# Convolution layer and attention layer, each followed by a routed 32-expert MLP

A Trainium2 kernel in Tile, and a series of changes to it. Each change is traced through the code, then its result is given.

The kernel runs a convolution layer and an attention layer, and follows each with a top-2 mixture of 32 experts. `route` orders the experts into 32 steps and splits each expert's tokens into full chunks of 128 and a tail. In `experts`, each step is a five-way `Switch`: arms 0 to 3 process a tail of that size class, and arm 4 processes a tail and then the full chunks in `whole`. While one expert is computed, `stage_s` builds a one-hot selection, `stage_a` gathers rows by indirect DMA and `stage_b` transposes them for coming experts. `K.buf` rotates named buffers by a Python counter that `branches` restores before each arm; generated semaphores order accesses to one buffer as the code lists them, so a rotation that is too short replaces data without a race.

## The inputs

The reference program's inputs, by name, type and shape:

~~~text
x: float32 [1, 1024, 1024]
c: float32 [1, 1024]
ctx: float32 [1, 256, 1024]
c_ctx: float32 [1024]
ada_w: float32 [2, 1024, 6144]
ada_b: float32 [2, 6144]
ln1_g: float32 [2, 1024]
ln1_b: float32 [2, 1024]
ln2_g: float32 [2, 1024]
ln2_b: float32 [2, 1024]
conv_w_in: float32 [1, 1024, 2560]
conv_w_out: float32 [1, 1024, 1024]
conv_a_dw_w: float32 [1, 31, 512]
conv_a_dw_b: float32 [1, 512]
conv_a_ln_g: float32 [1, 512]
conv_a_ln_b: float32 [1, 512]
conv_b_dw_w: float32 [1, 3, 512]
attn_w_in: float32 [1, 1024, 2304]
attn_w_out: float32 [1, 1024, 1024]
q_norm_g: float32 [1, 64]
k_norm_g: float32 [1, 64]
na_rel_bias: float32 [1, 8, 15, 31]
router_w1: float32 [2, 1024, 4]
router_b1: float32 [2, 4]
router_w2: float32 [2, 1024, 32]
router_b2: float32 [2, 32]
expert_w_gate: float32 [2, 32, 1024, 512]
expert_w_up: float32 [2, 32, 1024, 512]
expert_w_down: float32 [2, 32, 512, 1024]
~~~

## The kernel

This version passes the check below. Parts that the changes do not touch are left out, as marked.

~~~python
from contextlib import ExitStack
import numpy as np
import concourse.bass as bass
import concourse.tile as tile
from concourse import mybir
F32 = mybir.dt.float32
F32R = mybir.dt.float32r
BF = mybir.dt.bfloat16
I32 = mybir.dt.int32
AF = mybir.ActivationFunctionType
OP = mybir.AluOpType
AX = mybir.AxisListType
ET = mybir.EngineType
PS = bass.MemoryType.PSUM
DR = bass.MemoryType.DRAM
D = 1024
NL, NC = 1024, 256
NT = NL + NC
E = 32
ALPHA = 4.0 ** 0.25
LN_EPS = 1e-5
RMS_EPS = 1e-6
SCALE = 64 ** -0.5
NEG = -1e30
class Ctx:
    def __init__(self, nc, tc):
        self.nc, self.tc, self.bufs, self.sfx = nc, tc, {}, ""
    def buf(self, name, shape, dt, n=2, ps=False):
        if self.sfx and name in ("sel", "gf", "gi_i", "xg", "xT"):
            name, n = name + self.sfx, {"xT": 2, "gf": 2}.get(name, 1)
        if name not in self.bufs:
            pool = self.mps if ps else self.mp
            self.bufs[name] = [0, [pool.tile(list(shape), dt, name=f"{name}{i}") for i in range(n)]]
        b = self.bufs[name]
        b[0] += 1
        return b[1][b[0] % len(b[1])]
    def piece(self):
        t = self.ring[self.ring_i % len(self.ring)]
        self.ring_i += 1
        return t
NFIRST = 2
HEAVY, LIGHT = 7, 3
def step_of_rank():
    steps = list(range(NFIRST))
    rest = list(range(NFIRST, E))
    heavy, light = rest[:HEAVY], rest[HEAVY:]
    order = []
    for h in heavy:
        order += light[:LIGHT] + [h]
        light = light[LIGHT:]
    order = steps + order + light
    inv = [0] * E
    for i, r in enumerate(order):
        inv[r] = i
    return inv
def consts(K):
    nc, p = K.nc, K.cp
    K.iota_f = p.tile([128, 128], F32, name="iota_f")
    nc.gpsimd.iota(K.iota_f, pattern=[[1, 128]], base=0, channel_multiplier=0, allow_small_or_imprecise_dtypes=True)
    jp = p.tile([128, 128], F32, name="jp")
    nc.gpsimd.iota(jp, pattern=[[1, 128]], base=0, channel_multiplier=-1, allow_small_or_imprecise_dtypes=True)
    K.ident = p.tile([128, 128], F32, name="ident")
    nc.vector.tensor_scalar(K.ident, jp, 0.0, None, op0=OP.is_equal)
    K.before = p.tile([128, 128], BF, name="before")
    nc.vector.tensor_scalar(K.before, jp, 0.0, None, op0=OP.is_gt)
    K.ones_b = p.tile([128, 128], BF, name="ones_b")
    nc.vector.memset(K.ones_b, 1.0)
    K.onesf = p.tile([128, 64], F32, name="onesf")
    nc.vector.memset(K.onesf, 1.0)
    K.mean5 = p.tile([128, 128], F32, name="mean5")
    nc.vector.memset(K.mean5, 1.0 / 512.0)
    K.eps = p.tile([128, 2], F32, name="eps")
    nc.vector.memset(K.eps[:, 0:1], LN_EPS)
    nc.vector.memset(K.eps[:, 1:2], RMS_EPS)
    K.pcol = p.tile([128, 1], F32, name="pcol")
    nc.gpsimd.iota(K.pcol, pattern=[[1, 1]], base=0, channel_multiplier=1, allow_small_or_imprecise_dtypes=True)
    K.qcol = p.tile([128, 1], F32, name="qcol")
    K.hcol = p.tile([128, 1], F32, name="hcol")
# ... lines 79 to 82 left out
    for r in (2, 4):
        v = p.tile([128, r, 128 // r], BF, name=f"rep{r}")
# ... lines 85 to 87 left out
    K.thr = p.tile([128, 9], F32, name="thr")
    nc.gpsimd.iota(K.thr, pattern=[[128, 9]], base=128, channel_multiplier=0, allow_small_or_imprecise_dtypes=True)
    K.R = p.tile([128, 10, E, 4], BF, name="R")
# ... lines 91 to 94 left out
    K.dcol = p.tile([128, 1], F32, name="dcol")
    K.order = p.tile([128, E], F32, name="order")
    for r, i in enumerate(step_of_rank()):
        nc.vector.memset(K.order[:, r:r + 1], float(i))
    K.bonus = p.tile([128, E], F32, name="bonus")
    nc.vector.tensor_scalar(K.bonus, K.iota_f[:, 0:E], -1.0, float(E - 1), op0=OP.mult, op1=OP.add)
    for e in range(NFIRST):
        nc.vector.memset(K.bonus[:, e:e + 1], 1e6 * (NFIRST - e))
    K.posm = p.tile([128, 10, E], F32, name="posm")
    K.gates = p.tile([128, 10, 2], F32, name="gates")
    K.meta = p.tile([1, 4 * E], I32, name="meta")
    K.fcnt = p.tile([128, E], F32, name="fcnt")
def ada(K, l, third):
    nc, a = K.nc, K.a
    with K.tc.tile_pool(name="ada", bufs=1) as p, K.tc.tile_pool(name="adaps", bufs=1, space=PS) as pp:
        ab = p.tile([128, 512], F32, name="ab")
# ... lines 111 to 113 left out
        ps = pp.tile([128, 512], F32, name="adp")
# ... lines 115 to 123 left out
        s = p.tile([128, 512], F32, name="ads")
        nc.vector.tensor_tensor(s, ps, ab, op=OP.add)
        if third == 0:
            pt = pp.tile([128, 4, 128], F32, name="adt")
            for i in range(4):
                nc.tensor.transpose(pt[:, i], s[:, 128 * i:128 * i + 128], K.ident)
            K.cols[l] = K.cp.tile([128, 4, 4, 2], F32, name=f"cols{l}")
# ... lines 131 to 137 left out
def col(K, l, m, what, k):
    j, i = divmod(k, 4)
    return K.cols[l][:, i, 2 * what + j, m:m + 1]
def row_bc(K, pool, l, m, what, name):
    t = pool.tile([128, D], F32, name=name)
    K.nc.gpsimd.dma_start(t, K.adad[l, m:m + 1, what * D:what * D + D].partition_broadcast(128))
    return t
def ln_core(K, p, u, n):
    nc = K.nc
    st = p.tile([128, 2, 6], F32, name="ln_st")
    for i in range(2):
        nc.vector.bn_stats(st[:, i], u[:, 512 * i:512 * i + 512])
    mv = p.tile([128, 2], F32, name="ln_mv")
    nc.vector.bn_aggr(mv, st)
    r = p.tile([128, 2], F32, name="ln_r")
    nc.scalar.activation(r[:, 0:1], mv[:, 1:2], AF.Sqrt, bias=K.eps[:, 0:1])
    nc.vector.reciprocal(r[:, 0:1], r[:, 0:1])
    nc.vector.scalar_tensor_tensor(r[:, 1:2], mv[:, 0:1], -1.0, r[:, 0:1], op0=OP.mult, op1=OP.mult)
    nc.scalar.activation(n, u, AF.Identity, bias=r[:, 1:2], scale=r[:, 0:1])
class Post:
    def __init__(K_self, K, l, p, pp):
# ... lines 159 to 161 left out
        s.lg = p.tile([128, 10, 36], F32, name="lg", bufs=1)
        s.rw = p.tile([128, 8, 64], F32, name="rw", bufs=1)
        nc.scalar.dma_start(s.rw, a["rw"][l])
        s.rb = p.tile([128, 36], F32, name="rb", bufs=1)
        nc.scalar.dma_start(s.rb, a["rb"][l])
        s.g = p.tile([128, D], F32, name="ln1g", bufs=1)
        nc.scalar.dma_start(s.g, a["lnp"][l, 0:1].partition_broadcast(128))
        s.b = p.tile([128, D], F32, name="ln1b", bufs=1)
        nc.scalar.dma_start(s.b, a["lnp"][l, 1:2].partition_broadcast(128))
        s.m = None
    def cond(s, m):
        if s.m == m:
            return
        K, p, nc = s.K, s.p, s.K.nc
        s.m = m
        s.g1 = row_bc(K, p, s.l, m, 2, "g1")
        s.sh2 = row_bc(K, p, s.l, m, 3, "sh2")
        s.sc2 = row_bc(K, p, s.l, m, 4, "sc2")
        nc.vector.tensor_scalar(s.sc2, s.sc2, 1.0, None, op0=OP.add)
    def tile(s, t, y, x):
        K, p, pp, nc = s.K, s.p, s.pp, s.K.nc
        v = nc.vector
        u = p.tile([128, D], F32, name="u")
        for o in range(2):
            v.tensor_tensor(u[:, 512 * o:512 * o + 512], y[o], s.g1[:, 512 * o:512 * o + 512], op=OP.mult)
        v.scalar_tensor_tensor(u, x, ALPHA, u, op0=OP.mult, op1=OP.add)
        n = p.tile([128, D], F32, name="n")
        ln_core(K, p, u, n)
        v.tensor_tensor(n, n, s.g, op=OP.mult)
        v.tensor_tensor(n, n, s.b, op=OP.add)
        nc.scalar.dma_start(K.x1d[128 * t:128 * t + 128], n)
        h = p.tile([128, D], F32, name="h2")
        v.tensor_tensor(h, n, s.sc2, op=OP.mult)
        v.tensor_tensor(h, h, s.sh2, op=OP.add)
        nc.scalar.dma_start(K.h2d[128 * t:128 * t + 128], h)
        hT = p.tile([128, 8, 128], F32, name="h2T")
        for i in range(2):
            pt = pp.tile([128, 4, 128], F32, name="ptp")
            for k in range(4):
                c = 128 * (4 * i + k)
                nc.tensor.transpose(pt[:, k], h[:, c:c + 128], K.ident)
            nc.scalar.activation(hT[:, 4 * i:4 * i + 4], pt, AF.Copy)
        pl = pp.tile([128, 128], F32, name="pl")
        for k in range(8):
            nc.tensor.matmul(pl[0:64], s.rw[:, k], hT[:, k], start=(k == 0), stop=(k == 7))
        lt = p.tile([64, 128], F32, name="lt")
        v.tensor_copy(lt, pl[0:64])
        pq = pp.tile([128, 64], F32, name="pq")
        nc.tensor.transpose(pq, lt, K.ident[0:64, 0:64])
        v.tensor_tensor(s.lg[:, t], pq[:, 0:36], s.rb, op=OP.add)
PADA, PADB = 15, 1
LATA, CTXA, WA = 0, NL + 2 * PADA, NL + NC + 2 * PADA
LATB, CTXB, WB = 0, NL + 2 * PADB, NL + NC + 2 * PADB
CH = [(0, 512, 0), (512, 512, 0), (1024, 256, 1)]
def conv_layer(K):
    nc, tc, a = K.nc, K.tc, K.a
    v = nc.vector
    with ExitStack() as st:
        yp = st.enter_context(tc.tile_pool(name="yp", bufs=1))
        yT = yp.tile([128, 8, NT], F32, name="yT")
        with ExitStack() as s1:
            hp = s1.enter_context(tc.tile_pool(name="hp", bufs=1))
            wp = s1.enter_context(tc.tile_pool(name="cw", bufs=2))
            pp = s1.enter_context(tc.tile_pool(name="cps", bufs=1, space=PS))
            hT = hp.tile([128, 8, NT], F32, name="hT")
            for k in range(8):
                x = wp.tile([128, 1340], F32, name="pad", bufs=4)[:, :NT]
                nc.scalar.dma_start(x, a["xT"][:, k])
                for m, (c0, n) in enumerate(((0, NL), (NL, NC))):
                    v.tensor_scalar(hT[:, k, c0:c0 + n], x[:, c0:c0 + n], col(K, 0, m, 1, k), col(K, 0, m, 0, k),
                                    op0=OP.mult, op1=OP.add)
            small = {}
            for nm, n in (("dwa", 124), ("dba", 4), ("lga", 4), ("lba", 4), ("dwb", 12)):
                small[nm] = hp.tile([128, n], F32, name=nm)
                nc.scalar.dma_start(small[nm], a[nm])
            acc = hp.tile([128, 4, WA], F32, name="acc")
            def mm(ps, w, c, c0, n):
                for k in range(8):
                    nc.tensor.matmul(ps[:, :n], w[:, k, 128 * c:128 * c + 128], hT[:, k, c0:c0 + n],
                                     start=(k == 0), stop=(k == 7))
            for g in range(4):
# ... lines 243 to 246 left out
                pad = wp.tile([128, 1340], F32, name="pad", bufs=4)
# ... lines 248 to 250 left out
                for c0, n, m in CH:
                    pv = pp.tile([128, 512], F32, name="pv", bufs=2)
                    pg = pp.tile([128, 512], F32, name="pg", bufs=2)
                    mm(pg, w, 1, c0, n)
                    mm(pv, w, 0, c0, n)
                    sg = wp.tile([128, 512], F32, name="sg")
# ... lines 257 to 260 left out
                if g == 3:
# ... lines 262 to 264 left out
                    for d in range(1, 31):
                        tp = wp.tile([128, WA], F32, name="tap", bufs=1)
# ... lines 267 to 274 left out
            for g in range(4):
# ... lines 276 to 278 left out
                pad = wp.tile([128, 1340], F32, name="pad", bufs=4)
# ... lines 280 to 282 left out
                for c0, n, m in CH:
                    pv = pp.tile([128, 512], F32, name="pv", bufs=2)
                    pg = pp.tile([128, 512], F32, name="pg", bufs=2)
                    mm(pg, w, 1, c0, n)
                    mm(pv, w, 2, c0, n)
                    sg = wp.tile([128, 512], F32, name="sg")
# ... lines 289 to 291 left out
                cb = wp.tile([128, 1340], F32, name="pad", bufs=4)[:, :WB]
# ... lines 293 to 296 left out
                for c0, n, m in CH:
                    pv = pp.tile([128, 512], F32, name="pv", bufs=2)
# ... lines 299 to 301 left out
            for c0, n, m in CH:
                o = c0 if m == 0 else CTXA
                pm = pp.tile([128, 512], F32, name="pm")
                for g in range(4):
                    nc.tensor.matmul(pm[:, :n], K.mean5, acc[:, g, o:o + n], start=(g == 0), stop=(g == 3))
                pw = pp.tile([128, 512], F32, name="pw")
                for g in range(4):
                    v.tensor_tensor(acc[:, g, o:o + n], acc[:, g, o:o + n], pm[:, :n], op=OP.subtract)
                    sq = wp.tile([128, 512], F32, name="sg")
                    nc.scalar.activation(sq[:, :n], acc[:, g, o:o + n], AF.Square)
                    nc.tensor.matmul(pw[:, :n], K.mean5, sq[:, :n], start=(g == 0), stop=(g == 3))
                rs = wp.tile([128, 512], F32, name="rs")
# ... lines 314 to 327 left out
        p = st.enter_context(tc.tile_pool(name="post", bufs=2))
        pp = st.enter_context(tc.tile_pool(name="postps", bufs=1, space=PS))
# ... lines 330 to 332 left out
def mix_out(K, ps, yT, wo, T, xrow, pp, p):
    nc = K.nc
    for t in range(T):
        ps.cond(0 if t < 8 else 1)
        x = p.tile([128, D], F32, name="xres")
# ... lines 338 to 340 left out
        for o in range(2):
            y = pp.tile([128, 512], F32, name=f"py{o}", bufs=2)
# ... lines 343 to 346 left out
        ps.tile(t, ys, x)
def route(K, lg, T, p, pp):
# ... lines 349 to 353 left out
    def tl(shape, name, dt=F32):
        return p.tile(shape, dt, name="r_" + name, bufs=1)
# ... lines 356 to 366 left out
    v.tensor_tensor(x1, x1, K.iota_f[:, None, 0:4].to_broadcast([128, T, 4]), op=OP.add)
    gi = tl([128, T], "gi")
    v.tensor_reduce(gi, x1, axis=AX.X, op=OP.min)
    oh = tl([128, T, 4], "oh")
    v.tensor_tensor(oh, x1, gi[:, :, None].to_broadcast([128, T, 4]), op=OP.is_equal)
    pen = tl([128, T, 4], "pen")
    v.tensor_scalar(pen, oh, 1.0, 1e30, op0=OP.subtract, op1=OP.mult)
# ... lines 374 to 379 left out
    M = tl([128, T, E], "M", BF)
# ... lines 381 to 396 left out
    ps0 = pp.tile([128, T, E], F32, name="pl")
# ... lines 398 to 426 left out
    ps = pp.tile([128, T, E], F32, name="ptp")
    nc.tensor.matmul(ps, K.before, M, start=True, stop=True)
    ps2 = pp.tile([128, T, E], F32, name="pl")
# ... lines 430 to 433 left out
        v.tensor_tensor(run[:, t + 1], run[:, t], ps2[:, t], op=OP.add)
    cnt = run[:, T]
    v.tensor_tensor(posm, run[:, :T], ps, op=OP.add)
    f9 = tl([128, E, 9], "f9")
    v.tensor_tensor(f9, cnt[:, :, None].to_broadcast([128, E, 9]), K.thr[:, None, :].to_broadcast([128, E, 9]),
                    op=OP.is_gt)
    nf = tl([128, E], "nf")
    v.tensor_reduce(nf, f9, axis=AX.X, op=OP.add)
    v.tensor_scalar(K.fcnt, nf, 128.0, None, op0=OP.mult)
    tail = tl([128, E], "tail")
    v.tensor_tensor(tail, cnt, K.fcnt, op=OP.subtract)
    v.tensor_tensor(posm, posm, K.fcnt[:, None, :].to_broadcast([128, T, E]), op=OP.subtract)
    off = tl([128, T, E], "off")
    v.tensor_scalar(off, M, 1.0, 1e5, op0=OP.subtract, op1=OP.mult)
    v.tensor_tensor(posm, posm, off, op=OP.add)
    mt = tl([128, 4, E], "mt")
    v.tensor_scalar(mt[:, 0], tail, 0.0, None, op0=OP.is_gt)
    v.scalar_tensor_tensor(mt[:, 1], tail, 32.0, mt[:, 0], op0=OP.is_gt, op1=OP.add)
    v.scalar_tensor_tensor(mt[:, 2], tail, 64.0, mt[:, 1], op0=OP.is_gt, op1=OP.add)
    v.tensor_scalar(mt[:, 1], nf, 0.0, 4.0, op0=OP.is_gt, op1=OP.mult)
    v.tensor_tensor(mt[:, 0], mt[:, 1], mt[:, 2], op=OP.max)
    v.tensor_tensor(big, step[:, None, :].to_broadcast([128, E, E]), io[:, :, None].to_broadcast([128, E, E]),
                    op=OP.is_equal)
    v.tensor_tensor(big, big, io[:, None, :].to_broadcast([128, E, E]), op=OP.mult)
    v.tensor_reduce(mt[:, 1], big, axis=AX.X, op=OP.add)
    v.tensor_copy(mt[:, 3], nf)
    v.tensor_copy(K.meta, mt[0:1].rearrange("p a e -> p (a e)"))
    g = tl([128, T], "g")
    v.tensor_scalar(g, d, 1.0, None, op0=OP.add)
    v.reciprocal(g, g)
    v.tensor_tensor(gates[:, :, 0], g, pg, op=OP.mult)
    v.tensor_tensor(g, g, d, op=OP.mult)
    v.tensor_tensor(gates[:, :, 1], g, pg, op=OP.mult)
def sel(K, e, T, b=None, dcol=None):
    v = K.nc.vector
    pos = K.posm[:, :T, e]
    if b is not None or dcol is not None:
        pb = K.buf("pb", [128, 10], F32, 2)
        if dcol is not None:
            v.tensor_scalar(pb[:, :T], pos, dcol, None, op0=OP.add)
        else:
            v.tensor_scalar(pb[:, :T], pos, K.fcnt[:, e:e + 1], -128.0 * b, op0=OP.add, op1=OP.add)
        pos = pb[:, :T]
    s = K.buf("sel", [128, 10, 128], BF, 4)
    v.tensor_tensor(s[:, :T], K.iota_f[:, None, :].to_broadcast([128, T, 128]),
                    pos[:, :, None].to_broadcast([128, T, 128]), op=OP.is_equal)
    return s
def gidx(K, s, e, T):
    ps = K.buf("ps_i", [128, 4], F32, 1, True)
    for t in range(T):
        K.nc.tensor.matmul(ps, s[:, t], K.R[:, t, e, :], start=(t == 0), stop=(t == T - 1))
    return ps
def gather(K, e, T, s):
    nc, v = K.nc, K.nc.vector
    ps = gidx(K, s, e, T)
    g = K.buf("gf", [128, 4], F32, 4)
    v.tensor_copy(g, ps)
    gi = K.buf("gi_i", [128, 1], I32, 3)
    v.scalar_tensor_tensor(gi, g[:, 1:2], 128.0, g[:, 0:1], op0=OP.mult, op1=OP.add)
    xg = K.buf("xg", [128, D], F32, 2)
    nc.gpsimd.indirect_dma_start(out=xg, out_offset=None, in_=K.h2d,
                                 in_offset=bass.IndirectOffsetOnAxis(ap=gi[:, :1], axis=0))
    return xg, g
def scat_idx(K, g, T, rep, qc):
    v = K.nc.vector
    a = K.buf("sa", [128, 3], F32, 2)
    si = K.buf("si", [128, 1], I32, 2)
    v.scalar_tensor_tensor(a[:, 0:1], g[:, 1:2], 128.0, g[:, 0:1], op0=OP.mult, op1=OP.add)
    v.scalar_tensor_tensor(a[:, 1:2], g[:, 2:3], float(128 * T), a[:, 0:1], op0=OP.mult, op1=OP.add)
    v.scalar_tensor_tensor(a[:, 2:3], g[:, 3:4], -8192.0, a[:, 1:2], op0=OP.mult, op1=OP.add)
    if rep == 1:
        v.tensor_scalar(si, a[:, 2:3], 8192.0, None, op0=OP.add)
    else:
        v.tensor_scalar(a[:, 0:1], a[:, 2:3], 8192.0, float(rep), op0=OP.add, op1=OP.mult)
        v.tensor_scalar(si, a[:, 0:1], qc, None, op0=OP.add)
    return si
def transp(K, xg):
    nc = K.nc
    pt = K.buf("pt", [128, 8, 128], F32, 1, True)
    for k in range(8):
        nc.tensor.transpose(pt[:, k], xg[:, 128 * k:128 * k + 128], K.ident)
    xT = K.buf("xT", [128, 8, 128], F32, 2)
    nc.scalar.activation(xT[:, 0:4], pt[:, 0:4], AF.Copy)
    nc.vector.tensor_copy(xT[:, 4:8], pt[:, 4:8])
    return xT
def scatter(K, y, si, T, rep):
    n = 2 * 128 * T
    dst = K.ysk[0:n] if rep == 1 else K.ysk[0:n].rearrange("n (r d) -> (n r) d", r=rep)
    K.nc.gpsimd.indirect_dma_start(out=dst, out_offset=bass.IndirectOffsetOnAxis(ap=si[:, :1], axis=0), in_=y,
                                   in_offset=None, bounds_check=n * rep - 1, oob_is_err=False)
def arm(K, cls, xT, w, g, T, fill=None, late=None):
    nc, v = K.nc, K.nc.vector
    if cls:
        nc.scalar.preload_act_table(AF.Silu)
    rep = {0: 0, 1: 4, 2: 2, 3: 1}[cls]
    if cls == 3:
        G = K.buf("psG", [128, 512], F32, 1, True)
        U = K.buf("psU", [128, 512], F32, 1, True)
        for o, out in enumerate((G, U)):
            for k in range(8):
                nc.tensor.matmul(out, xT[:, k], w[k // 4][:, k % 4, 512 * o:512 * o + 512], start=(k == 0), stop=(k == 7))
        W = 512
    elif cls:
        n, W = 128 // rep, 512 // rep
        GU = K.buf("psG", [128, 512], F32, 1, True)[:, :2 * W].rearrange("p (g c) -> p g c", g=2)
        for k in range(8):
            wk = w[k // 4][:, k % 4].rearrange("p (g c) -> p g c", g=2)
            for j in range(rep):
                nc.tensor.matmul(GU[n * j:n * j + n], xT[:, k, 0:n], wk[:, :, W * j:W * j + W], start=(k == 0),
                                 stop=(k == 7))
        G, U = GU[:, 0], GU[:, 1]
    if cls:
        sg = K.buf("sg", [128, 512], F32, 1)
        h = K.buf("h", [128, 512], F32, 1)
        nc.scalar.activation(sg[:, :W], G, AF.Silu)
        v.tensor_tensor(h[:, :W], sg[:, :W], U, op=OP.mult)
    if rep > 1:
        gb = K.buf("gb", [128, 4], BF, 2)
        v.tensor_copy(gb, g)
        pr = K.buf("ps_i", [128, 4], F32, 1, True)
        nc.tensor.matmul(pr, K.rep[rep], gb, start=True, stop=True)
        g = K.buf("gs", [128, 4], F32, 2)
        v.tensor_copy(g, pr)
    if fill:
        fill()
    if cls:
        ph = K.buf("ph", [128, 4, 128], F32, 1, True)
        nch = W // 128
        for c in range(nch):
            nc.tensor.transpose(ph[:, c], h[:, 128 * c:128 * c + 128], K.ident)
        hT = K.buf("hT", [128, 4, 128], F32, 1)
        nc.scalar.activation(hT[:, :nch], ph[:, :nch], AF.Copy)
        si = scat_idx(K, g, T, rep, {1: None, 2: K.hcol, 4: K.qcol}[rep])
    if late:
        late()
    if not cls:
        return
    y = K.buf("y", [128, D], F32, 2)
    if rep == 1:
        for o in range(2):
            Y = K.buf(f"psY{o}", [128, 512], F32, 1, True)
            for c in range(4):
                nc.tensor.matmul(Y, hT[:, c], w[2][:, c, 512 * o:512 * o + 512], start=(c == 0), stop=(c == 3))
            if o:
                nc.scalar.activation(y[:, 512:], Y, AF.Copy)
            else:
                v.tensor_copy(y[:, :512], Y)
        scatter(K, y, si, T, 1)
    else:
        Wd = D // rep
        Y = K.buf("psY0", [128, 512], F32, 1, True)
        for j in range(rep):
            for c in range(nch):
                for q in range(rep):
                    nc.tensor.matmul(Y[n * q:n * q + n, :Wd], hT[:, c, n * j:n * j + n],
                                     w[2][:, j * nch + c, Wd * q:Wd * q + Wd], start=(j == 0 and c == 0),
                                     stop=(j == rep - 1 and c == nch - 1))
        v.tensor_copy(y[:, :Wd], Y[:, :Wd])
        scatter(K, y[:, :Wd], si, T, rep)
def vload(nc, ap, engs, lo, hi):
    return nc.values_load_multi_w_load_instructions(ap, engines=engs, min_val=lo, max_val=hi, bass_reorder=False)[1][0]
NRX = 5
NSTAT = 3
def experts(K, l, T):
    nc, tc = K.nc, K.tc
    A, B, W, SEL = {}, {}, {}, {}
    n_ring = len(K.ring)
    def meta(what, i, engs, lo, hi):
        c = what * E + i
        return vload(nc, K.meta[0:1, c:c + 1], engs, lo, hi)
    def stage_w(p0, p1):
        p = p0
        while p < min(p1, 3 * E):
            i = p // 3
            qs = range(p % 3, min(3, p1 - 3 * i))
            p += len(qs)
            for q in qs:
                W.setdefault(i, []).append(K.piece())
            if i < NFIRST:
                for q in qs:
                    nc.sync.dma_start(W[i][q], K.a["we"][l, i, q])
            else:
                arm_i = meta(0, i, [ET.SP], 0, 4)
                with tc.If(arm_i > 0):
                    e = meta(1, i, [ET.SP], 0, E - 1)
                    src = K.a["we"][l, bass.ds(e, 1)].rearrange("a q p n -> (a q) p n")
                    for q in qs:
                        nc.sync.dma_start(W[i][q], src[q])
    def wk(i):
        return [w.rearrange("p (k n) -> p k n", k=4) for w in W[i]]
    def stage_s(i):
        if i < E:
            SEL[i] = sel(K, i, T)
    def stage_a(i):
        if i < E:
            A[i] = gather(K, i, T, SEL[i])
    def stage_b(i):
        if i < E:
            B[i] = transp(K, A[i][0])
    def branches(it):
        keep = {k: b[0] for k, b in K.bufs.items()}
        for c in it:
            for k in K.bufs:
                K.bufs[k][0] = keep.get(k, 0)
            yield c
    def f_gather(i, b):
        K.sfx = "_f"
        r = gather(K, i, T, sel(K, i, T, b))
        K.sfx = ""
        return r
    def f_transp(xg):
        K.sfx = "_f"
        r = transp(K, xg)
        K.sfx = ""
        return r
    def whole(i, b, xT, g, nf):
        keep = {k: v[0] for k, v in K.bufs.items()}
        with tc.If(nf > b + 1) as cmp:
            if b + 1 < NSTAT:
                xg2, g2 = f_gather(i, b + 1)
                nxt = []
                arm(K, 3, xT, wk(i), g, T, fill=lambda: nxt.append(f_transp(xg2)))
                whole(i, b + 1, nxt[0], g2, nf)
            else:
                arm(K, 3, xT, wk(i), g, T)
                nc.vector.tensor_scalar(K.dcol, K.fcnt[:, i:i + 1], -128.0 * NSTAT, None, op0=OP.add)
                with tc.For_i(NSTAT, nf, 1):
                    K.sfx = "_f"
                    xg2, g2 = gather(K, i, T, sel(K, i, T, None, K.dcol))
                    nc.vector.tensor_scalar(K.dcol, K.dcol, -128.0, None, op0=OP.add)
                    xT2 = transp(K, xg2)
                    K.sfx = ""
                    arm(K, 3, xT2, wk(i), g2, T)
        for k in K.bufs:
            K.bufs[k][0] = keep.get(k, 0)
        with cmp.Else():
            arm(K, 3, xT, wk(i), g, T)
    stage_w(0, n_ring)
    for i in range(3):
        stage_s(i)
    stage_a(0)
    stage_a(1)
    stage_b(0)
    for i in range(E):
        which = meta(0, i, mybir.ALL_ENGINES, 0, 4)
        def fill():
            stage_a(i + 2)
            stage_b(i + 1)
        def late():
            stage_s(i + 3)
        xT, g = B[i], A[i][1]
        for c in branches(tc.Switch(which, 5)):
            if c < 4:
                arm(K, c, xT, wk(i), g, T, fill, late)
            else:
                nf = meta(3, i, mybir.ALL_ENGINES, 0, 9)
                tcl = meta(2, i, mybir.ALL_ENGINES, 0, 3)
                xg2, g2 = f_gather(i, 0)
                nxt = []
                def fill2():
                    fill()
                    nxt.append(f_transp(xg2))
                for cc in branches(tc.Switch(tcl, 4)):
                    if cc:
                        arm(K, cc, xT, wk(i), g, T, fill2, late)
                whole(i, 0, nxt[0], g2, nf)
        stage_w(3 * i + n_ring, 3 * i + 3 + n_ring)
def moe(K, l, T):
    tc = K.tc
    K.bufs = {}
    with tc.tile_pool(name="mp", bufs=1) as K.mp, tc.tile_pool(name="mps", bufs=1, space=PS) as K.mps:
        base = K.ring
        K.ring = base[K.ring_i % len(base):] + base[:K.ring_i % len(base)] + \
            [K.mp.tile([128, 4096], F32, name=f"ringx{i}") for i in range(NRX)]
        K.ring_i = 0
        with tc.manual_schedule():
            experts(K, l, T)
        K.ring, K.ring_i = base, 0
def norm2(K, l, T, out):
    nc, tc, a = K.nc, K.tc, K.a
    v = nc.vector
    with tc.tile_pool(name="n2", bufs=2) as p:
        g = p.tile([128, D], F32, name="ln2g", bufs=1)
        nc.scalar.dma_start(g, a["lnp"][l, 2:3].partition_broadcast(128))
        b = p.tile([128, D], F32, name="ln2b", bufs=1)
        nc.scalar.dma_start(b, a["lnp"][l, 3:4].partition_broadcast(128))
        g2 = [row_bc(K, p, l, m, 5, f"g2_{m}") for m in range(2 if T > 8 else 1)]
        for t in range(T):
            y = p.tile([128, 2, D], F32, name="yy")
            nc.sync.dma_start(y, K.ysk[0:256 * T].rearrange("(k t p) d -> t p k d", k=2, p=128)[t])
            x = p.tile([128, D], F32, name="x1")
            nc.scalar.dma_start(x, K.x1d[128 * t:128 * t + 128])
            s = p.tile([128, D], F32, name="s")
            v.tensor_scalar(s, y[:, 0], K.gates[:, t, 0:1], None, op0=OP.mult)
            v.scalar_tensor_tensor(s, y[:, 1], K.gates[:, t, 1:2], s, op0=OP.mult, op1=OP.add)
            v.tensor_tensor(s, s, g2[0 if t < 8 else 1], op=OP.mult)
            v.scalar_tensor_tensor(s, x, ALPHA, s, op0=OP.mult, op1=OP.add)
            n = p.tile([128, D], F32, name="n")
            ln_core(K, p, s, n)
            v.tensor_tensor(n, n, g, op=OP.mult)
            v.tensor_tensor(n, n, b, op=OP.add)
            nc.scalar.dma_start(out[128 * t:128 * t + 128], n)
def split(K, p, z, n, dup, name):
    nc = K.nc
    r = 2 if dup else 1
    s = p.tile([128, n, 2 * r, 64], F32R, name=name)
    nc.scalar.activation(s[:, :, 0:r], z[:, :, None, :].to_broadcast([128, n, r, 64]), AF.Copy)
    nc.vector.tensor_tensor(s[:, :, r:2 * r], z[:, :, None, :].to_broadcast([128, n, r, 64]),
                            s[:, :, 0:r].bitcast(F32), op=OP.subtract)
    return s
def rms_rope(K, p, z, n, gain, rope):
    nc, v = K.nc, K.nc.vector
    z3 = z.rearrange("p (n d) -> p n d", d=64)
    sq = p.tile([128, 8, 64], F32, name="rr_sq", bufs=1)[:, :n]
    nc.scalar.activation(sq, z3, AF.Square)
    ss = p.tile([128, 8], F32, name="rr_ss")[:, :n]
# ... lines 750 to 752 left out
    q = p.tile([128, 8, 64], F32, name="rr_q", bufs=1)[:, :n]
# ... lines 754 to 758 left out
    o = p.tile([128, 8, 64], F32, name="rr_o", bufs=1)[:, :n]
    w = p.tile([128, 8, 64], F32, name="rr_w", bufs=1)[:, :n]
# ... lines 761 to 770 left out
def attn_layer(K):
    nc, tc, a = K.nc, K.tc, K.a
    v = nc.vector
    with ExitStack() as st:
        with ExitStack() as s1:
            gp = s1.enter_context(tc.tile_pool(name="gq", bufs=1))
            Qs = gp.tile([128, 8, NL], F32R, name="Qs")
            Ks = gp.tile([128, 2, 2, NT], F32R, name="Ks")
            Vc = gp.tile([128, 10, 128], F32, name="Vc")
            with ExitStack() as s2:
                hp = s2.enter_context(tc.tile_pool(name="ah", bufs=1))
                p = s2.enter_context(tc.tile_pool(name="aw", bufs=2))
                pp = s2.enter_context(tc.tile_pool(name="aps", bufs=2, space=PS))
                hT = hp.tile([128, 8, NT], F32, name="ahT")
                rope = hp.tile([128, 8, 2, 64], F32, name="rope")
                nc.scalar.dma_start(rope, a["rope"])
                qkg = hp.tile([128, 2, 64], F32, name="qkg")
                nc.scalar.dma_start(qkg, a["qkg"])
                for t in range(10):
                    m = 0 if t < 8 else 1
                    x = p.tile([128, D], F32, name="x2")
                    nc.scalar.dma_start(x, K.x2d[128 * t:128 * t + 128])
                    for i in range(2):
                        pt = pp.tile([128, 4, 128], F32, name="apt")
# ... lines 795 to 801 left out
                def proj(w, n, t):
                    ps = pp.tile([128, 512], F32, name="apz")
                    for k in range(8):
                        nc.tensor.matmul(ps[:, :n], hT[:, k, 128 * t:128 * t + 128], w[:, k], start=(k == 0),
                                         stop=(k == 7))
                    return ps[:, :n]
                def weights(i, n):
                    w = K.piece()
                    nc.sync.dma_start(w[:, :8 * n], a["wat"][i][:, :8 * n])
                    return w[:, :8 * n].rearrange("p (k n) -> p k n", k=8)
                def to_cols(s, dst, nb):
                    for i0 in range(0, nb, 4):
                        pt = pp.tile([128, 4, 128], F32, name="apt")
                        c = min(4, nb - i0)
                        for i in range(c):
                            nc.tensor.transpose(pt[:, i], s[:, i0 + i].bitcast(F32), K.ident)
                        dst(i0, c, pt[:, :c])
# ... lines 819 to 834 left out
                for i in range(3):
                    w = weights(2 + i, 512)
                    for t in range(8 if i == 0 else 10):
                        z = proj(w, 512, t)
                        zs = p.tile([128, 512], F32, name="zs")
# ... lines 840 to 848 left out
        p = st.enter_context(tc.tile_pool(name="post1", bufs=2))
        pp = st.enter_context(tc.tile_pool(name="postps1", bufs=1, space=PS))
        ps = Post(K, 1, p, pp)
        def oload(t):
            o = p.tile([128, 8, 128], F32, name="ol")
            nc.sync.dma_start(o, K.od[:, :, 128 * t:128 * t + 128].rearrange("c p n -> p c n"))
            return o
        mix_out(K, ps, oload, wo, 8, lambda t: K.x2d[128 * t:128 * t + 128], pp, p)
        route(K, ps.lg, 8, p, pp)
def attend(K, p, pp, Sm, nk, s_scale, PT, j, sums):
    nc, v = K.nc, K.nc.vector
    mx = p.tile([128, 2], F32, name="mx", bufs=4)
    v.tensor_reduce(mx[:, 0:1], Sm, axis=AX.X, op=OP.max)
    v.tensor_scalar(mx[:, 1:2], mx[:, 0:1], -s_scale, None, op0=OP.mult)
    P = p.tile([128, nk], F32, name="P")
    nc.scalar.activation(P, Sm, AF.Exp, bias=mx[:, 1:2], scale=s_scale, accum_out=sums)
    for i0 in range(0, nk // 128, 4):
        c = min(4, nk // 128 - i0)
        pt = pp.tile([128, 4, 128], F32, name="ppt", bufs=1)
# ... lines 868 to 874 left out
def out_pair(K, p, pp, PT, nch, vof, sums, dst):
    nc, v = K.nc, K.nc.vector
    O = pp.tile([128, 2, 128], F32, name="pO", bufs=1)
# ... lines 878 to 880 left out
    rc = p.tile([128, 2], F32, name="rc")
    v.reciprocal(rc, sums)
    dg = p.tile([128, 2, 128], F32, name="dg")
# ... lines 884 to 886 left out
    rb = p.tile([128, 128], F32, name="rb")
    nc.scalar.activation(rb, O[:, 1], AF.Copy)
    o = p.tile([128, 128], F32, name="o_pair")
    v.tensor_tensor(o, O[:, 0], rb, op=OP.mult)
    nc.sync.dma_start(dst, o)
def gqa(K, Qs, Ks, Vc):
    nc, tc = K.nc, K.tc
    with tc.tile_pool(name="ga", bufs=2) as p, tc.tile_pool(name="gps", bufs=2, space=PS) as pp:
        for t in range(8):
            for c in range(4):
                kv = c // 2
                PT = p.tile([128, 2, 10, 128], F32, name="PT")
                sums = p.tile([128, 2], F32, name="sums")
                for j in range(2):
                    h = 2 * c + j
                    S = pp.tile([128, NT], F32, name="S")
# ... lines 903 to 908 left out
def na_rows(t):
    if t < 2:
        return 0, 4
    if t > 5:
        return 4, 4
    return t - 2, 5
def na(K):
    nc, tc, a = K.nc, K.tc, K.a
    v = nc.vector
    with tc.tile_pool(name="nv", bufs=1) as vp, tc.tile_pool(name="na", bufs=2) as p, tc.tile_pool(name="nps", bufs=2, space=PS) as pp:
        Vd = vp.tile([128, 10, 512], F32, name="Vd")
        nc.scalar.dma_start(Vd, K.zd[2].rearrange("(t p) n -> p t n", p=128))
        for c in range(4):
            Q = p.tile([128, 2, NL], F32R, name="nQ", bufs=1)
            Kk = p.tile([128, 2, 2, NT], F32R, name="nK", bufs=1)
            bias = p.tile([128, 2, 1536], F32, name="nb", bufs=1)
            nc.scalar.dma_start(bias, a["nab"][:, 2 * c:2 * c + 2])
            for i in range(2):
                for t in range(8 if i == 0 else 10):
                    z = p.tile([128, 128], F32, name="nz", bufs=3)
# ... lines 929 to 932 left out
                    pt = pp.tile([128, 4, 128], F32, name="ppt", bufs=1)
# ... lines 934 to 937 left out
            for t in range(8):
# ... lines 939 to 944 left out
                PT = p.tile([128, 2, 7, 128], F32, name="nPT")
                sums = p.tile([128, 2], F32, name="sums")
                for j in range(2):
                    S = pp.tile([128, 3, 512], F32, name="nS")
# ... lines 949 to 953 left out
                    SS = p.tile([128, 896], F32, name="SS")
# ... lines 955 to 962 left out
def body(nc, tc, a, out, dbg=None):
    K = Ctx(nc, tc)
    K.a = a
    with ExitStack() as st:
        K.cp = st.enter_context(tc.tile_pool(name="cp", bufs=1))
        rp = st.enter_context(tc.tile_pool(name="ringp", bufs=1))
        dp = st.enter_context(tc.tile_pool(name="dram", bufs=1, space=DR))
        K.ring, K.ring_i = [rp.tile([128, 4096], F32, name=f"ring{i}") for i in range(3)], 0
        def dram(name, shape):
            return dbg[name] if dbg and name in dbg else dp.tile(shape, F32, name=name)
# ... lines 973 to 981 left out
        cc = K.cp.tile([128, 8, 2], F32, name="cc")
        nc.scalar.dma_start(cc, a["cc"])
        K.sT = K.cp.tile([128, 8, 32], F32, name="sT")
# ... lines 985 to 996 left out
def layout(i):
# ... lines 998 to 1000 left out
    r["xr"] = f(xr)
    r["xT"] = f(xr.T.reshape(8, 128, NT).transpose(1, 0, 2))
    r["cc"] = f(np.stack([i["c"][0], i["c_ctx"]], -1).reshape(8, 128, 2).transpose(1, 0, 2))
    r["adaw"] = f(i["ada_w"].reshape(2, 4, 2, 128, 3, 2048).transpose(0, 4, 1, 3, 2, 5)).reshape(2, 3, 4, 128, 4096)
# ... lines 1005 to 1057 left out
def kernel(**inputs):
# ... lines 1059 to 1063 left out
    for name, v in arrays.items():
        feed[f"in_{name}_dram"] = v
        a[name] = nc.dram_tensor(f"in_{name}_dram", v.shape, mybir.dt.from_np(v.dtype), kind="ExternalInput").ap()
    out = nc.dram_tensor("out_0_dram", (NL, D), F32, kind="ExternalOutput").ap()
# ... lines 1068 to 1072 left out
~~~

## The check

Each version is built for the chip and then run in the instruction-level simulator with its race detector on. The run must end, and the outputs must be finite and agree with the reference within bounds. A version can fail by a data race (a PSUM bank conflict among them), a semaphore race, a deadlock, NaN or inf, wrong values, a read of memory that it has not written, or a refusal by the build. The simulator fills memory that was never written with NaN and refuses most reads of bytes that still belong to an earlier tile. Tile gives a tile its slot at its first write; tiles of one tag take their slots in the order in which the code first writes them, while other ready work may be reordered; a deadlock over slots is found when the kernel is built.

## Change 1, to the kernel above

~~~diff
--- before.py
+++ after.py
@@ -27,7 +27,7 @@
         self.nc, self.tc, self.bufs, self.sfx = nc, tc, {}, ""
     def buf(self, name, shape, dt, n=2, ps=False):
         if self.sfx and name in ("sel", "gf", "gi_i", "xg", "xT"):
-            name, n = name + self.sfx, {"xT": 2, "gf": 2}.get(name, 1)
+            name, n = name + self.sfx, {"xT": 2, "gf": 2, "xg": 1, "sel": 1, "gi_i": 2}[name]
         if name not in self.bufs:
             pool = self.mps if ps else self.mp
             self.bufs[name] = [0, [pool.tile(list(shape), dt, name=f"{name}{i}") for i in range(n)]]
@@ -474,7 +474,7 @@
         else:
             v.tensor_scalar(pb[:, :T], pos, K.fcnt[:, e:e + 1], -128.0 * b, op0=OP.add, op1=OP.add)
         pos = pb[:, :T]
-    s = K.buf("sel", [128, 10, 128], BF, 4)
+    s = K.buf("sel", [128, 10, 128], BF, 3)
     v.tensor_tensor(s[:, :T], K.iota_f[:, None, :].to_broadcast([128, T, 128]),
                     pos[:, :, None].to_broadcast([128, T, 128]), op=OP.is_equal)
     return s
@@ -486,18 +486,18 @@
 def gather(K, e, T, s):
     nc, v = K.nc, K.nc.vector
     ps = gidx(K, s, e, T)
-    g = K.buf("gf", [128, 4], F32, 4)
+    g = K.buf("gf", [128, 4], F32, 5)
     v.tensor_copy(g, ps)
-    gi = K.buf("gi_i", [128, 1], I32, 3)
+    gi = K.buf("gi_i", [128, 1], I32, 4)
     v.scalar_tensor_tensor(gi, g[:, 1:2], 128.0, g[:, 0:1], op0=OP.mult, op1=OP.add)
-    xg = K.buf("xg", [128, D], F32, 2)
+    xg = K.buf("xg", [128, D], F32, 3)
     nc.gpsimd.indirect_dma_start(out=xg, out_offset=None, in_=K.h2d,
                                  in_offset=bass.IndirectOffsetOnAxis(ap=gi[:, :1], axis=0))
     return xg, g
 def scat_idx(K, g, T, rep, qc):
     v = K.nc.vector
-    a = K.buf("sa", [128, 3], F32, 2)
-    si = K.buf("si", [128, 1], I32, 2)
+    a = K.buf("sa", [128, 3], F32, 4)
+    si = K.buf("si", [128, 1], I32, 4)
     v.scalar_tensor_tensor(a[:, 0:1], g[:, 1:2], 128.0, g[:, 0:1], op0=OP.mult, op1=OP.add)
     v.scalar_tensor_tensor(a[:, 1:2], g[:, 2:3], float(128 * T), a[:, 0:1], op0=OP.mult, op1=OP.add)
     v.scalar_tensor_tensor(a[:, 2:3], g[:, 3:4], -8192.0, a[:, 1:2], op0=OP.mult, op1=OP.add)
@@ -568,7 +568,7 @@
         late()
     if not cls:
         return
-    y = K.buf("y", [128, D], F32, 2)
+    y = K.buf("y", [128, D], F32, 3)
     if rep == 1:
         for o in range(2):
             Y = K.buf(f"psY{o}", [128, 512], F32, 1, True)
@@ -624,9 +624,13 @@
     def stage_s(i):
         if i < E:
             SEL[i] = sel(K, i, T)
+    heavy = {0} | set(step_of_rank()[NFIRST:NFIRST + HEAVY])
+    F0 = {}
     def stage_a(i):
         if i < E:
             A[i] = gather(K, i, T, SEL[i])
+            if i in heavy:
+                F0[i] = f_gather(i, 0)
     def stage_b(i):
         if i < E:
             B[i] = transp(K, A[i][0])
@@ -636,8 +640,8 @@
             for k in K.bufs:
                 K.bufs[k][0] = keep.get(k, 0)
             yield c
-    def f_gather(i, b):
-        K.sfx = "_f"
+    def f_gather(i, b, sfx="_f"):
+        K.sfx = sfx
         r = gather(K, i, T, sel(K, i, T, b))
         K.sfx = ""
         return r
@@ -671,16 +675,16 @@
     stage_w(0, n_ring)
     for i in range(3):
         stage_s(i)
-    stage_a(0)
-    stage_a(1)
+        stage_a(i)
+    stage_s(3)
     stage_b(0)
     for i in range(E):
         which = meta(0, i, mybir.ALL_ENGINES, 0, 4)
         def fill():
-            stage_a(i + 2)
+            stage_a(i + 3)
             stage_b(i + 1)
         def late():
-            stage_s(i + 3)
+            stage_s(i + 4)
         xT, g = B[i], A[i][1]
         for c in branches(tc.Switch(which, 5)):
             if c < 4:
@@ -688,7 +692,7 @@
             else:
                 nf = meta(3, i, mybir.ALL_ENGINES, 0, 9)
                 tcl = meta(2, i, mybir.ALL_ENGINES, 0, 3)
-                xg2, g2 = f_gather(i, 0)
+                xg2, g2 = F0[i] if i in heavy else f_gather(i, 0)
                 nxt = []
                 def fill2():
                     fill()
~~~

The change gathers rows one expert further ahead, stages each heavy expert's first full chunk early through the `_f` buffers, and resizes several rotations. Two things are to be checked: whether the `xg_f` and `gf_f` buffers named in `F0[i]` are those every `Switch` arm fills and stay intact until used, and whether three `sel` buffers keep each `SEL` until its `stage_a`.

`buf` raises a name's counter and indexes by it. `branches` restores the counters before each arm, so the dictionaries keep what arm 4, traced last, named. `F0[0]` takes count 1 of `gf_f`, and arm 4 of step 1 takes count 2. In step 2, arms 0 to 3 run `stage_a(5)` at count 3, which is `gf_f1`. Arm 4 spends count 3 on `f_gather(2, 0)`, so its `stage_a(5)` takes count 4 and `F0[5]` names `gf_f0`. `xg_f` has one buffer, so there the arms agree.

Step 2 holds rank 9, from `light`, and its tail arm fills `gf_f1`. In step 5, `whole` hands `gf_f0` to `arm`, and `scat_idx` reads `g[:, 1:2]`. No staging for step 5 wrote that buffer on this path; unless an earlier full chunk filled it, as arm 4 of step 1 would, its bytes still belong to an earlier pool's tile.

`SEL[0]` to `SEL[3]` take `sel` buffers 1, 2, 0, 1, each read by `stage_a` before its reuse; in the loop `stage_a(i + 3)` precedes `stage_s(i + 4)`. That place holds; the read of `gf_f0` is refused.

Verdict: it reads memory that it has not written, or goes out of bounds.

Result: the version read memory that it had not written, or went out of bounds.

~~~text
RuntimeError: Attempt to read data for sbuf tensor gf_f0_2309 (id: 294) accessed memory that's potentially conflicting with
  - h2_1994 (line 193, 
~~~

## Change 2, to the kernel above

~~~diff
--- before.py
+++ after.py
@@ -671,8 +671,8 @@
     stage_w(0, n_ring)
     for i in range(3):
         stage_s(i)
-    stage_a(0)
-    stage_a(1)
+        stage_a(i)
+    stage_s(3)
     stage_b(0)
     for i in range(E):
         which = meta(0, i, mybir.ALL_ENGINES, 0, 4)
~~~

The change makes the prologue of `experts` gather three experts and select a fourth before `stage_b(0)`, leaving the loop and buffer counts alone. Two things are to be checked: whether the two `xg` buffers still hold each expert's own rows when `stage_b` transposes them, and whether the four `sel` buffers keep each `SEL` valid until `stage_a` reads it, given the loop's repeated staging.

`gather` takes its rows from `K.buf("xg", [128, D], F32, 2)`, whose counter is raised before indexing. The three prologue calls put `A[0]` in `xg1`, `A[1]` in `xg0` and `A[2]` in `xg1` again. The third gather stands before `stage_b(0)`, so the eight transposes for expert 0 read expert 2's rows. In step 0, `fill` calls `stage_a(2)` once more at count 4, which is `xg0`, over `A[1]`; `stage_b(1)` follows and also reads expert 2's rows.

`SEL[0]` to `SEL[3]` take `sel` buffers 1, 2, 3 and 0. Step 0 reads `SEL[2]` in buffer 3, then `late` stages `SEL[3]` again in buffer 1, and step 1 reads it there. The repeat shifts the rotation by one and overwrites nothing still needed.

The index buffers `gf1` and `gf2` still hold the values of experts 0 and 1. Their tails are scattered to the right rows of `ysk`, so every value is finite, but the products come from expert 2's tokens and the output is wrong.

Verdict: it gives wrong values.

Result: the version gave wrong values.

~~~text
output 0 (1, 1024, 1024): relative error 3.638e-02 (under 2e-2 is asked for); farthest at (0, 961, 51): 0.5936715006828308 for -0.3605234920978546
~~~

## Change 3, to the kernel above

~~~diff
--- before.py
+++ after.py
@@ -27,7 +27,7 @@
         self.nc, self.tc, self.bufs, self.sfx = nc, tc, {}, ""
     def buf(self, name, shape, dt, n=2, ps=False):
         if self.sfx and name in ("sel", "gf", "gi_i", "xg", "xT"):
-            name, n = name + self.sfx, {"xT": 2, "gf": 2}.get(name, 1)
+            name, n = name + self.sfx, {"xT": 2, "gf": 2, "xg": 1, "sel": 1, "gi_i": 2}[name]
         if name not in self.bufs:
             pool = self.mps if ps else self.mp
             self.bufs[name] = [0, [pool.tile(list(shape), dt, name=f"{name}{i}") for i in range(n)]]
@@ -474,7 +474,7 @@
         else:
             v.tensor_scalar(pb[:, :T], pos, K.fcnt[:, e:e + 1], -128.0 * b, op0=OP.add, op1=OP.add)
         pos = pb[:, :T]
-    s = K.buf("sel", [128, 10, 128], BF, 4)
+    s = K.buf("sel", [128, 10, 128], BF, 3)
     v.tensor_tensor(s[:, :T], K.iota_f[:, None, :].to_broadcast([128, T, 128]),
                     pos[:, :, None].to_broadcast([128, T, 128]), op=OP.is_equal)
     return s
@@ -496,8 +496,8 @@
     return xg, g
 def scat_idx(K, g, T, rep, qc):
     v = K.nc.vector
-    a = K.buf("sa", [128, 3], F32, 2)
-    si = K.buf("si", [128, 1], I32, 2)
+    a = K.buf("sa", [128, 3], F32, 4)
+    si = K.buf("si", [128, 1], I32, 4)
     v.scalar_tensor_tensor(a[:, 0:1], g[:, 1:2], 128.0, g[:, 0:1], op0=OP.mult, op1=OP.add)
     v.scalar_tensor_tensor(a[:, 1:2], g[:, 2:3], float(128 * T), a[:, 0:1], op0=OP.mult, op1=OP.add)
     v.scalar_tensor_tensor(a[:, 2:3], g[:, 3:4], -8192.0, a[:, 1:2], op0=OP.mult, op1=OP.add)
@@ -568,7 +568,7 @@
         late()
     if not cls:
         return
-    y = K.buf("y", [128, D], F32, 2)
+    y = K.buf("y", [128, D], F32, 3)
     if rep == 1:
         for o in range(2):
             Y = K.buf(f"psY{o}", [128, 512], F32, 1, True)
@@ -624,9 +624,13 @@
     def stage_s(i):
         if i < E:
             SEL[i] = sel(K, i, T)
+    heavy = {0} | set(step_of_rank()[NFIRST:NFIRST + HEAVY])
+    F0 = {}
     def stage_a(i):
         if i < E:
             A[i] = gather(K, i, T, SEL[i])
+            if i in heavy:
+                F0[i] = f_gather(i, 0, "_h")
     def stage_b(i):
         if i < E:
             B[i] = transp(K, A[i][0])
@@ -636,8 +640,8 @@
             for k in K.bufs:
                 K.bufs[k][0] = keep.get(k, 0)
             yield c
-    def f_gather(i, b):
-        K.sfx = "_f"
+    def f_gather(i, b, sfx="_f"):
+        K.sfx = sfx
         r = gather(K, i, T, sel(K, i, T, b))
         K.sfx = ""
         return r
@@ -671,16 +675,16 @@
     stage_w(0, n_ring)
     for i in range(3):
         stage_s(i)
-    stage_a(0)
-    stage_a(1)
+        stage_a(i)
+    stage_s(3)
     stage_b(0)
     for i in range(E):
         which = meta(0, i, mybir.ALL_ENGINES, 0, 4)
         def fill():
-            stage_a(i + 2)
+            stage_a(i + 3)
             stage_b(i + 1)
         def late():
-            stage_s(i + 3)
+            stage_s(i + 4)
         xT, g = B[i], A[i][1]
         for c in branches(tc.Switch(which, 5)):
             if c < 4:
@@ -688,7 +692,7 @@
             else:
                 nf = meta(3, i, mybir.ALL_ENGINES, 0, 9)
                 tcl = meta(2, i, mybir.ALL_ENGINES, 0, 3)
-                xg2, g2 = f_gather(i, 0)
+                xg2, g2 = F0[i] if i in heavy else f_gather(i, 0)
                 nxt = []
                 def fill2():
                     fill()
~~~

The change gathers one expert further ahead, stages heavy experts' first full chunks in `_h` buffers, and resizes `sel`, `sa`, `si` and `y`. Two things are to be checked: whether four `gf` buffers keep expert `i`'s values until `scat_idx` after `stage_a(i + 3)`, and whether two `xg` buffers keep expert `i + 1`'s rows until `stage_b(i + 1)`.

`stage_a` advances `gf` once per expert, so `A[i]` holds count `i + 1` of four. In step `i`, `fill` runs `stage_a(i + 3)` at count `i + 4`. The difference is 3, so the gather writes another buffer, and `scat_idx` after `fill` reads expert `i`'s own indices. The early full chunks use `gf_h` and do not move this counter.

`xg` has two buffers and the same counts. The prologue puts `A[0]`, `A[1]` and `A[2]` in `xg1`, `xg0` and `xg1`, all before `stage_b(0)`, so expert 0's transposes read expert 2's rows. In step `i`, `stage_a(i + 3)` writes count `i + 4`, and then `stage_b(i + 1)` reads count `i + 2`. The two have the same parity: the buffer was refilled one line earlier, and `B[i + 1]` holds the rows of expert `i + 3`.

This repeats up to step 28, whose `stage_a(31)` is the last gather, so experts 0 to 29 compute their tails on other tokens. The indices in `gf` are right, so finite but wrong values fill `ysk`.

Verdict: it gives wrong values.

Result: the version gave wrong values.

~~~text
output 0 (1, 1024, 1024): relative error 1.083e-01 (under 2e-2 is asked for); farthest at (0, 356, 455): 2.07617449760437 for 0.43659520149230957
~~~

## Change 4, to the kernel above

~~~diff
--- before.py
+++ after.py
@@ -27,7 +27,7 @@
         self.nc, self.tc, self.bufs, self.sfx = nc, tc, {}, ""
     def buf(self, name, shape, dt, n=2, ps=False):
         if self.sfx and name in ("sel", "gf", "gi_i", "xg", "xT"):
-            name, n = name + self.sfx, {"xT": 2, "gf": 2}.get(name, 1)
+            name, n = name + self.sfx, {"xT": 2, "gf": 2, "xg": 1, "sel": 1, "gi_i": 2}[name]
         if name not in self.bufs:
             pool = self.mps if ps else self.mp
             self.bufs[name] = [0, [pool.tile(list(shape), dt, name=f"{name}{i}") for i in range(n)]]
@@ -474,7 +474,7 @@
         else:
             v.tensor_scalar(pb[:, :T], pos, K.fcnt[:, e:e + 1], -128.0 * b, op0=OP.add, op1=OP.add)
         pos = pb[:, :T]
-    s = K.buf("sel", [128, 10, 128], BF, 4)
+    s = K.buf("sel", [128, 10, 128], BF, 3)
     v.tensor_tensor(s[:, :T], K.iota_f[:, None, :].to_broadcast([128, T, 128]),
                     pos[:, :, None].to_broadcast([128, T, 128]), op=OP.is_equal)
     return s
@@ -486,18 +486,18 @@
 def gather(K, e, T, s):
     nc, v = K.nc, K.nc.vector
     ps = gidx(K, s, e, T)
-    g = K.buf("gf", [128, 4], F32, 4)
+    g = K.buf("gf", [128, 4], F32, 5)
     v.tensor_copy(g, ps)
-    gi = K.buf("gi_i", [128, 1], I32, 3)
+    gi = K.buf("gi_i", [128, 1], I32, 4)
     v.scalar_tensor_tensor(gi, g[:, 1:2], 128.0, g[:, 0:1], op0=OP.mult, op1=OP.add)
-    xg = K.buf("xg", [128, D], F32, 2)
+    xg = K.buf("xg", [128, D], F32, 3)
     nc.gpsimd.indirect_dma_start(out=xg, out_offset=None, in_=K.h2d,
                                  in_offset=bass.IndirectOffsetOnAxis(ap=gi[:, :1], axis=0))
     return xg, g
 def scat_idx(K, g, T, rep, qc):
     v = K.nc.vector
-    a = K.buf("sa", [128, 3], F32, 2)
-    si = K.buf("si", [128, 1], I32, 2)
+    a = K.buf("sa", [128, 3], F32, 4)
+    si = K.buf("si", [128, 1], I32, 4)
     v.scalar_tensor_tensor(a[:, 0:1], g[:, 1:2], 128.0, g[:, 0:1], op0=OP.mult, op1=OP.add)
     v.scalar_tensor_tensor(a[:, 1:2], g[:, 2:3], float(128 * T), a[:, 0:1], op0=OP.mult, op1=OP.add)
     v.scalar_tensor_tensor(a[:, 2:3], g[:, 3:4], -8192.0, a[:, 1:2], op0=OP.mult, op1=OP.add)
@@ -568,7 +568,7 @@
         late()
     if not cls:
         return
-    y = K.buf("y", [128, D], F32, 2)
+    y = K.buf("y", [128, D], F32, 3)
     if rep == 1:
         for o in range(2):
             Y = K.buf(f"psY{o}", [128, 512], F32, 1, True)
@@ -624,9 +624,13 @@
     def stage_s(i):
         if i < E:
             SEL[i] = sel(K, i, T)
+    heavy = {0} | set(step_of_rank()[NFIRST:NFIRST + HEAVY])
+    F0 = {}
     def stage_a(i):
         if i < E:
             A[i] = gather(K, i, T, SEL[i])
+            if i in heavy:
+                F0[i] = f_gather(i, 0, "_h")
     def stage_b(i):
         if i < E:
             B[i] = transp(K, A[i][0])
@@ -636,8 +640,8 @@
             for k in K.bufs:
                 K.bufs[k][0] = keep.get(k, 0)
             yield c
-    def f_gather(i, b):
-        K.sfx = "_f"
+    def f_gather(i, b, sfx="_f"):
+        K.sfx = sfx
         r = gather(K, i, T, sel(K, i, T, b))
         K.sfx = ""
         return r
@@ -669,18 +673,18 @@
         with cmp.Else():
             arm(K, 3, xT, wk(i), g, T)
     stage_w(0, n_ring)
+    for i in range(4):
+        stage_s(i)
     for i in range(3):
-        stage_s(i)
-    stage_a(0)
-    stage_a(1)
+        stage_a(i)
     stage_b(0)
     for i in range(E):
         which = meta(0, i, mybir.ALL_ENGINES, 0, 4)
         def fill():
-            stage_a(i + 2)
+            stage_a(i + 3)
             stage_b(i + 1)
         def late():
-            stage_s(i + 3)
+            stage_s(i + 4)
         xT, g = B[i], A[i][1]
         for c in branches(tc.Switch(which, 5)):
             if c < 4:
@@ -688,7 +692,7 @@
             else:
                 nf = meta(3, i, mybir.ALL_ENGINES, 0, 9)
                 tcl = meta(2, i, mybir.ALL_ENGINES, 0, 3)
-                xg2, g2 = f_gather(i, 0)
+                xg2, g2 = F0[i] if i in heavy else f_gather(i, 0)
                 nxt = []
                 def fill2():
                     fill()
~~~

The change gathers one expert further ahead, stages heavy experts' chunks in `_h` buffers, sets `sel` to three buffers, and runs four prologue `stage_s` calls before the gathers. Two things are to be checked: whether `SEL[0]` is intact when `stage_a(0)` reads it, and whether every `Switch` arm leaves a heavy expert's chunk in the `_h` buffers that `F0[i]` names.

`sel` now rotates over three buffers, and the counter is raised before indexing. The four prologue calls of `stage_s` put `SEL[0]` in buffer 1, `SEL[1]` in 2, `SEL[2]` in 0 and `SEL[3]` in 1. All four writes stand before `stage_a(0)`, so its `gidx` multiplies expert 3's one-hot columns, and `A[0]` holds expert 3's tail tokens, both as rows and as indices.

The `_h` names advance only in `stage_a` of a heavy step. In step 2 every arm that calls `fill` runs `stage_a(5)` once from the same restored counters, because `f_gather(2, 0)` in arm 4 counts on `_f`. All arms name `xg_h0` and `gf_h0`, so that place holds.

What decides is the tail of expert 0. Step 0 scatters by the indices in `A[0]`, and no other step selects expert 0's tail. Its rows of `ysk`, apart from tokens that are also in expert 3's tail, are never written in the first layer. They stay NaN, and `norm2` loads them into `y`.

Verdict: it produces NaN or inf.

Result: the version produced NaN or inf.

~~~text
NonfiniteError: ysk_68 has 8192 nan elements, 3.125%
~~~

## Change 5, to the kernel above

~~~diff
--- before.py
+++ after.py
@@ -27,7 +27,7 @@
         self.nc, self.tc, self.bufs, self.sfx = nc, tc, {}, ""
     def buf(self, name, shape, dt, n=2, ps=False):
         if self.sfx and name in ("sel", "gf", "gi_i", "xg", "xT"):
-            name, n = name + self.sfx, {"xT": 2, "gf": 2}.get(name, 1)
+            name, n = name + self.sfx, {"xT": 2, "gf": 2, "xg": 1, "sel": 1, "gi_i": 2}[name]
         if name not in self.bufs:
             pool = self.mps if ps else self.mp
             self.bufs[name] = [0, [pool.tile(list(shape), dt, name=f"{name}{i}") for i in range(n)]]
@@ -474,7 +474,7 @@
         else:
             v.tensor_scalar(pb[:, :T], pos, K.fcnt[:, e:e + 1], -128.0 * b, op0=OP.add, op1=OP.add)
         pos = pb[:, :T]
-    s = K.buf("sel", [128, 10, 128], BF, 4)
+    s = K.buf("sel", [128, 10, 128], BF, 3)
     v.tensor_tensor(s[:, :T], K.iota_f[:, None, :].to_broadcast([128, T, 128]),
                     pos[:, :, None].to_broadcast([128, T, 128]), op=OP.is_equal)
     return s
@@ -486,18 +486,18 @@
 def gather(K, e, T, s):
     nc, v = K.nc, K.nc.vector
     ps = gidx(K, s, e, T)
-    g = K.buf("gf", [128, 4], F32, 4)
+    g = K.buf("gf", [128, 4], F32, 5)
     v.tensor_copy(g, ps)
-    gi = K.buf("gi_i", [128, 1], I32, 3)
+    gi = K.buf("gi_i", [128, 1], I32, 4)
     v.scalar_tensor_tensor(gi, g[:, 1:2], 128.0, g[:, 0:1], op0=OP.mult, op1=OP.add)
-    xg = K.buf("xg", [128, D], F32, 2)
+    xg = K.buf("xg", [128, D], F32, 3)
     nc.gpsimd.indirect_dma_start(out=xg, out_offset=None, in_=K.h2d,
                                  in_offset=bass.IndirectOffsetOnAxis(ap=gi[:, :1], axis=0))
     return xg, g
 def scat_idx(K, g, T, rep, qc):
     v = K.nc.vector
-    a = K.buf("sa", [128, 3], F32, 2)
-    si = K.buf("si", [128, 1], I32, 2)
+    a = K.buf("sa", [128, 3], F32, 4)
+    si = K.buf("si", [128, 1], I32, 4)
     v.scalar_tensor_tensor(a[:, 0:1], g[:, 1:2], 128.0, g[:, 0:1], op0=OP.mult, op1=OP.add)
     v.scalar_tensor_tensor(a[:, 1:2], g[:, 2:3], float(128 * T), a[:, 0:1], op0=OP.mult, op1=OP.add)
     v.scalar_tensor_tensor(a[:, 2:3], g[:, 3:4], -8192.0, a[:, 1:2], op0=OP.mult, op1=OP.add)
@@ -568,7 +568,7 @@
         late()
     if not cls:
         return
-    y = K.buf("y", [128, D], F32, 2)
+    y = K.buf("y", [128, D], F32, 3)
     if rep == 1:
         for o in range(2):
             Y = K.buf(f"psY{o}", [128, 512], F32, 1, True)
@@ -624,9 +624,13 @@
     def stage_s(i):
         if i < E:
             SEL[i] = sel(K, i, T)
+    heavy = {0} | set(step_of_rank()[NFIRST:NFIRST + HEAVY])
+    F0 = {}
     def stage_a(i):
         if i < E:
             A[i] = gather(K, i, T, SEL[i])
+            if i in heavy:
+                F0[i] = f_gather(i, 0, "_h")
     def stage_b(i):
         if i < E:
             B[i] = transp(K, A[i][0])
@@ -636,8 +640,8 @@
             for k in K.bufs:
                 K.bufs[k][0] = keep.get(k, 0)
             yield c
-    def f_gather(i, b):
-        K.sfx = "_f"
+    def f_gather(i, b, sfx="_f"):
+        K.sfx = sfx
         r = gather(K, i, T, sel(K, i, T, b))
         K.sfx = ""
         return r
@@ -671,16 +675,16 @@
     stage_w(0, n_ring)
     for i in range(3):
         stage_s(i)
-    stage_a(0)
-    stage_a(1)
+        stage_a(i)
+    stage_s(3)
     stage_b(0)
     for i in range(E):
         which = meta(0, i, mybir.ALL_ENGINES, 0, 4)
         def fill():
-            stage_a(i + 2)
+            stage_a(i + 3)
             stage_b(i + 1)
         def late():
-            stage_s(i + 3)
+            stage_s(i + 4)
         xT, g = B[i], A[i][1]
         for c in branches(tc.Switch(which, 5)):
             if c < 4:
@@ -688,7 +692,7 @@
             else:
                 nf = meta(3, i, mybir.ALL_ENGINES, 0, 9)
                 tcl = meta(2, i, mybir.ALL_ENGINES, 0, 3)
-                xg2, g2 = f_gather(i, 0)
+                xg2, g2 = F0[i] if i in heavy else f_gather(i, 0)
                 nxt = []
                 def fill2():
                     fill()
~~~

The change gathers one expert further ahead, stages heavy experts' first full chunks in separate `_h` buffers, and resizes several rotations with interleaved prologue staging. Two things are to be checked: whether three `xg` buffers keep expert `i + 1`'s rows across `stage_a(i + 3)`, and whether every `Switch` arm fills the `xg_h` and `gf_h` buffers that `F0[i]` names, untouched until used.

`A[i]` holds count `i + 1` of `xg`, now three buffers. The prologue fills buffers 1, 2 and 0, and `stage_b(0)` reads buffer 1. In step `i`, `stage_a(i + 3)` writes count `i + 4`, the buffer of `A[i]`, which `stage_b(i)` transposed in step `i - 1` or in the prologue. `stage_b(i + 1)` then reads count `i + 2`, a different buffer, so expert `i + 1`'s rows are intact.

The `_h` counters move only in `stage_a` of a heavy step. `F0[0]` takes `gf_h1`. In step 2, arms 0 to 3 and the tail arms inside arm 4 each run `stage_a(5)` once from count 1, since `f_gather(2, 0)` counts on `_f`. All fill `xg_h0` and `gf_h0`, the pair in `F0[5]`. Arm 4's inner arm 0 calls no `fill`, but `f9` is computed with `is_gt`, so an expert with a full chunk always has a tail.

Steps 3 and 4 and `whole` gather only into plain and `_f` buffers, and the next heavy staging, `stage_a(9)`, comes in step 6. Step 5 thus reads its own chunk, and the later heavy steps, four apart, repeat this. `sel` with three buffers holds too: the prologue uses 1, 2, 0, 1, each read before reuse.

Verdict: it passes the check.

Result: the version passed the check.

## Change 6, on top of change 5

~~~diff
--- before.py
+++ after.py
@@ -624,7 +624,7 @@
     def stage_s(i):
         if i < E:
             SEL[i] = sel(K, i, T)
-    heavy = {0} | set(step_of_rank()[NFIRST:NFIRST + HEAVY])
+    heavy = set(range(NFIRST)) | set(step_of_rank()[NFIRST:NFIRST + HEAVY])
     F0 = {}
     def stage_a(i):
         if i < E:
~~~

The change adds expert 1 to the `heavy` set, so that the prologue also gathers its first full chunk into the `_h` buffers. Two things are to be checked: whether `gf_h` keeps the values of both `F0[0]` and `F0[1]` until `whole` uses them, and whether `xg_h` still holds expert 0's rows when `f_transp` reads them in step 0.

`gf_h` has two buffers. `stage_a(0)` takes count 1, `gf_h1`, and `stage_a(1)`, whose expert is now in `heavy`, takes count 2, `gf_h0`. The next heavy staging is `stage_a(5)` in step 2 at count 3, after `whole` of steps 0 and 1 has read both. The indices in `F0[0]` and `F0[1]` hold.

`xg_h` has one buffer: the size table gives `"xg": 1`. In the prologue, `stage_a(0)` gathers expert 0's first full chunk into `xg_h0`, and `stage_a(1)` gathers expert 1's into the same buffer, before the loop starts. The only reader of expert 0's chunk is `f_transp(xg2)` in arm 4 of step 0. The generated dependencies order that read after both gathers, so its transposes take expert 1's rows.

`whole(0, 0, nxt[0], g2, nf)` then multiplies them by expert 0's weights and scatters by `gf_h1`. Expert 0's own 128 rows of `ysk` receive finite products of other tokens. Expert 1's chunk is intact in step 1, so the damage, in each layer where expert 0 has a full chunk, is that one chunk with wrong values.

Verdict: it gives wrong values.

Result: the version gave wrong values.

~~~text
output 0 (1, 1024, 1024): relative error 2.094e-02 (under 2e-2 is asked for); farthest at (0, 166, 782): 0.18770083785057068 for -0.5264766216278076
~~~
